# A change to a kernel

A Trainium2 kernel in raw Bass. Each change is traced through the code before it is run; then its result is given, and at the end why.

## The inputs

From the reference program:

~~~python
D_MODEL = 1024
BATCH = 1
SEQ = 256
DEPTH = 2
DEC_BATCH = 1
DEC_SEQ = 64
PAST_LEN = 128
CHUNK = 64
H_A = 4
DK_A = 128
DV_A = 128
CONV_W = 4
H_B = 4
DH_B = 64
BAND_CHUNKS = 8
REL_CLIP = 128
H_C = 4
DK_C = 64
DV_C = 64
ROPE_BASE = 10000.0
D_FF = 2816
EPS = 1e-6
NEG_INF = -1e30
MIX_A = H_A * DV_A
MIX_B = H_B * DH_B
MIX_C = H_C * DV_C
MIX = MIX_A + MIX_B + MIX_C
CONV_DIM = 2 * H_A * DK_A + H_A * DV_A
BAND = BAND_CHUNKS * CHUNK
IN_SIZES = (CONV_DIM, MIX_A, H_A, H_A, MIX_B, MIX_B, MIX_B, H_C * DK_C, H_C * DK_C, MIX_C, MIX_C)
IN_COLS = sum(IN_SIZES)
kernel_name = "hybrid_streaming_encoder_step"
_drawn_inputs = setup_inputs
def setup_inputs(seed: int = 0) -> dict:
    key = jax.random.key(seed)
    ks = jax.random.split(key, 32)
    f32 = jnp.float32
    nrm = lambda k, shape, scale: jax.random.normal(k, shape, f32) * scale
    band_len = min(BAND, PAST_LEN)
    dt = jnp.exp(jax.random.uniform(ks[20], (DEPTH, H_A), f32, math.log(1e-3), math.log(1e-1)))
    return {
        "x_prompt": nrm(ks[0], (BATCH, SEQ, D_MODEL), 1.0),
        "x_sample": nrm(ks[1], (DEC_BATCH, DEC_SEQ, D_MODEL), 1.0),
        "state_gdn": nrm(ks[2], (DEPTH, DEC_BATCH, H_A, DK_A, DV_A), DK_A ** -0.5),
        "state_conv": nrm(ks[3], (DEPTH, DEC_BATCH, CONV_W - 1, CONV_DIM), 1.0),
        "cache_band_k": nrm(ks[4], (DEPTH, DEC_BATCH, band_len, H_B, DH_B), 1.0),
        "cache_band_v": nrm(ks[5], (DEPTH, DEC_BATCH, band_len, H_B, DH_B), 1.0),
        "state_ret": nrm(ks[6], (DEPTH, DEC_BATCH, H_C, DK_C, DV_C), 0.5),
        "norm_ffn1": 1.0 + nrm(ks[7], (DEPTH, D_MODEL), 0.02),
        "w_ffn1_gate": nrm(ks[8], (DEPTH, D_MODEL, D_FF), D_MODEL ** -0.5),
        "w_ffn1_up": nrm(ks[9], (DEPTH, D_MODEL, D_FF), D_MODEL ** -0.5),
        "w_ffn1_down": nrm(ks[10], (DEPTH, D_FF, D_MODEL), D_FF ** -0.5),
        "norm_mix": 1.0 + nrm(ks[11], (DEPTH, D_MODEL), 0.02),
        "w_in": nrm(ks[12], (DEPTH, D_MODEL, IN_COLS), D_MODEL ** -0.5),
        "conv_w": nrm(ks[13], (DEPTH, CONV_W, CONV_DIM), CONV_W ** -0.5),
        "a_log": jnp.log(jax.random.uniform(ks[14], (DEPTH, H_A), f32, 1.0, 16.0)),
        "dt_bias": dt + jnp.log(-jnp.expm1(-dt)),
        "gdn_norm": 1.0 + nrm(ks[15], (DEPTH, DV_A), 0.02),
        "rel_bias": nrm(ks[16], (DEPTH, H_B, 2 * REL_CLIP + 1), 0.1),
        "w_out": nrm(ks[17], (DEPTH, MIX, D_MODEL), MIX ** -0.5),
        "norm_ffn2": 1.0 + nrm(ks[18], (DEPTH, D_MODEL), 0.02),
        "w_ffn2_gate": nrm(ks[19], (DEPTH, D_MODEL, D_FF), D_MODEL ** -0.5),
        "w_ffn2_up": nrm(ks[21], (DEPTH, D_MODEL, D_FF), D_MODEL ** -0.5),
        "w_ffn2_down": nrm(ks[22], (DEPTH, D_FF, D_MODEL), D_FF ** -0.5),
        "norm_final": 1.0 + nrm(ks[23], (D_MODEL,), 0.02),
    }
def setup_inputs(seed=0):
    import zlib
    import numpy as np
    out = dict(_drawn_inputs(seed))
    spreads = {}
    factors = {'norm_ffn1': 3.756,
     'gdn_norm': 22.617,
     'rel_bias': 23.104,
     'norm_ffn2': 5.332,
     'norm_final': 8.48,
     'cache_band_k': 3.996,
     'cache_band_v': 3.036}
    for name, (base, spread) in spreads.items():
        noise = np.random.default_rng([zlib.crc32(name.encode()), seed]).standard_normal(out[name].shape)
        drawn = base * np.exp(spread * noise) if base else spread * noise
        out[name] = jnp.asarray(drawn.astype(out[name].dtype))
    for name, factor in factors.items():
        out[name] = (out[name] * factor).astype(out[name].dtype)
    return out
~~~

## The kernel

This version passes the check below. Parts that the changes do not touch are left out, as marked.

~~~python
from contextlib import ExitStack
import math
import numpy as np
import concourse.bass as bass
from concourse import mybir
F32 = mybir.dt.float32
F32R = mybir.dt.float32r
ACT = mybir.ActivationFunctionType
ALU = mybir.AluOpType
AX_X = mybir.AxisListType.X
P = 128
DEPTH, D_MODEL, D_FF = 2, 1024, 2816
SEQ, DEC = 256, 64
T = SEQ + DEC
# ... lines 15 to 20 left out
H = 4
# ... lines 22 to 31 left out
RAW, SPLIT = 3, 2
# ... lines 33 to 41 left out
BUFFERS = ("vb", "kt", "aT", "Vt", "U", "Us", "Vn", "Ysb", "lm")
PAR_LOADS = 6
FIRST_CONSTS = 2 * P + 2
IN_UNITS = [("qb", 0, 2056), ("kb", 0, 2312), ("tail", 0, TAIL0), ("conv", 2, 512), ("conv", 3, 768),
            ("vb", 0, 2568), ("conv", 0, 0), ("conv", 1, 256), ("conv", 4, 1024), ("conv", 5, 1280),
# ... lines 47 to 50 left out
CONV_SEQ = [i for kind, i, _ in IN_UNITS if kind == "conv"]
CONV_POS = {i: at for at, i in enumerate(CONV_SEQ)}
PARTS = 4
HB, QB = 64, 32
LEVELS = {t: [s for s in (2, 4, 8, 16, 32, 64) if s < L] for t, (_, _, L) in enumerate(TILES)}
def work(text):
# ... lines 57 to 87 stand in the diff
lo:14:0 out:13 z:2:16 cqv:0 cqw:0 ctv:0 lo:14:1 conv:5:1 cqv:1 qd:1 cqw:1 z:0:64 z:1:64 lo:15:0 ctv:1 Rv:0 lo:15:1
kSv:1 Rv:1 qs:1 lo:16:0 lo:16:1 ctv:2 out:14 qs:2 qd:2 cqw:2 cqv:2 out:15 lo:17:0 og:0 kSv:2 lo:17:1 cmv:0 cmv:1 cg:0
gg:0 cg:1 og:1 gg:1 zg:0 zg:1 og:2 zg:2 Rv:2 Suv:1 lx res:0 Suv:2
""")
POOL_WORK = work("""
pad:2 pad:3 ug:1 pad:0 ug:0 last:3 pad:1 last:2 last:0 ug:2 pad:4 last:1 pad:5 last:4 sl:0 last:5 sl:1 sl:2 sl:3
sl:4 sl:5 sl:6 sl:7 store:r2 store:g1 store:btok store:lc store:r1 store:g2
# ... lines 95 to 100 left out
            seen[step[0]] = seen.get(step[0], 0) + 1
            out[step] = seen[step[0]]
    return out
RANK = ranks(PE_WORK, ACT_WORK, DVE_WORK, POOL_WORK)
SPLIT_ORDER = (4, 5, 6, 7, 0, 1, 2, 3)
# ... lines 106 to 112 stand in the diff
        if s == ("stat",):
            yield ("stat", 1)
        elif s[0] not in ("part", "proj", "tail"):
            yield s
    yield ("stat", 2)
# ... lines 118 to 124 left out
    return u + 1 - (u in (U_IN + TAIL + 1, U_IN + TAIL + 2, U_OUT + 3, U_OUT + 4))
def unit_cols(u):
    if u == U_IN + TAIL:
        return KD * QB
    return DOWN_K * P if any(u0 + 2 * NJ <= u < u0 + U_FFN for u0 in (U_FFN1, U_FFN2)) else SLOT
# ... lines 130 to 137 stand in the diff
    i = np.arange(P)
    f = np.float32
    parts = {}
    parts["ident"] = np.eye(P, dtype=f)
    parts["ones"] = np.ones((P, P), f)
    parts["eps"] = np.full((P, 1), EPS, f)
# ... lines 144 to 164 left out
    for L in (128, 64):
# ... lines 166 to 172 left out
def build(nc, x_prompt, x_sample, state_gdn, state_conv, cache_k, cache_v, state_ret, norm_ffn1, w_g1, w_u1, w_d1,
# ... lines 174 to 177 left out
    with ctx:
        def sb(name, shape, dt=F32):
            return ctx.enter_context(nc.sbuf_tensor(name, shape, dt))
        def sem(name):
            return ctx.enter_context(nc.semaphore(name))
# ... lines 183 to 194 left out
        rstd = sb("rstd", [P, T])
        par_all = sb("par_all", [P, DEPTH, NPAR])
        bias = sb("bias", [P, H, 256])
        ck = sb("ck", [P, 256])
        cv = sb("cv", [P, 256])
# ... lines 200 to 206 left out
        with ExitStack() as ffn:
            act_hi = ffn.enter_context(nc.sbuf_tensor("act_hi", [P, KF, T], F32R))
            act_lo = ffn.enter_context(nc.sbuf_tensor("act_lo", [P, KF, T], F32R))
            gs = ffn.enter_context(nc.sbuf_tensor("gs", [P, 2, T], F32))
# ... lines 211 to 219 left out
        with ExitStack() as mixed:
            mixed.enter_context(nc.sbuf_tensor("q_rows", [P, 4 * CW + 8], F32))
# ... lines 222 to 225 left out
        bq = sb("bq", [P, 2, T])
        bk = sb("bk", [P, 2, T])
        bv = sb("bv", [P, 2, T])
        vb0, kt0 = sb("vb0", [P, H, P]), sb("kt0", [P, H, P])
        gc = sb("gc", [P, 2, T])
# ... lines 231 to 238 stand in the diff
            return buf.rearrange("p h l -> p (h l)")[:, at:at + H * n].rearrange("p (h l) -> p h l", h=H)
        B = []
        for t in range(2):
            made = dict(vb0=vb0, kt0=kt0)
            if t == 1:
# ... lines 244 to 247 left out
            B.append({n: (made[f"{n}{t}"] if f"{n}{t}" in made else sb(f"{n}{t}", [P, H, P]))[:, :, :]
                      for n in "vb kt aT Vt U Us Vn".split()})
        B.append({n: sb(f"{n}2", [P, H, P])[:, :, :] for n in ("vb", "kt", "Vn")})
        B[2].update({n: sb(f"{n}2", [P, H, DEC])[:, :, :] for n in ("U", "lm", "aT", "Ysb")}, Us=B[0]["Us"],
                    Vt=square(B[2]["Vn"], H * DEC, DEC))
        B[1].update(lm=sb("lm1", [P, H, P])[:, :, :], Ysb=sb("Ysb1", [P, H, DEC])[:, :, :])
# ... lines 254 to 259 left out
        eD = [None, B[1]["Us"], square(early, H * P + H * DEC, DEC)]
# ... lines 261 to 271 left out
        osq, rno = (B[0][n].rearrange("p h l -> p (h l)") for n in ("Us", "Vn"))
# ... lines 273 to 275 left out
        oC = sb("oC", [P, 2, T])
        mx = sb("mx", [P, 3, 3, 2])
        pT0 = sb("pT", [P, 512])
        pT = [pT0, B[2]["kt"].rearrange("p h v -> p (h v)")]
        btk = sb("btk", [P, 3, 256])
        btv = sb("btv", [P, 3, 256])
        kcT = ck[:, :].rearrange("p (b t) -> p b t", b=2)
        ctk, ctv = ck, cv
# ... lines 284 to 287 left out
        def C(name, rows=P, cols=None):
            at, n = CAT[name]
            return cst[0:rows, at:at + (cols or n)]
# ... lines 291 to 310 left out
            def S(name, n):
                return marks[name], layer * PER_LAYER[name] + n
# ... lines 313 to 325 left out
        def small(key):
            return psum[:, 4 + USE[key][0], :]
# ... lines 328 to 337 left out
            def wait_filled(eng, key):
                k, n = use(key)
                eng.wait_ge(filled[k], n + 1)
# ... lines 341 to 344 left out
        class Engine:
# ... lines 346 to 352 left out
            def do(self, ins, name=None):
                if name is None:
                    self.done += 1
                    ins.then_inc(self.step, 1)
                    self.eng.wait_ge(self.step, self.done)
                    return
                self.counts[name] = self.counts.get(name, 0) + 1
                ins.then_inc(marks[name], 1)
                self.eng.wait_ge(marks[name], self.counts[name])
            def drain(self, ins, key):
                k, n = USE[key]
                ins.then_inc(drained[k], 1)
                self.eng.wait_ge(drained[k], self.layer * BANK_USES[k] + n + 1)
# ... lines 366 to 426 left out
                return pool.tensor_tensor(spare[:, n:n + 1], C("eps"), C("eps"), ALU.add)
# ... lines 428 to 434 left out
                pool.tensor_scalar(tmp[0:L, t, 0:L], C("ident", L, L), rs[0:L, t:t + 1], None, ALU.mult).then_inc(spread_rs, 1)
# ... lines 436 to 551 left out
        def _(pe):
# ... lines 553 to 636 left out
                in_turn(pe, 1, NJ, 0, gate_up)
                in_turn(pe, KD if last else 2, KD, 0 if last else 2, down)
            def turn_out(k):
                pe.wait_ge(END["hh_fin"], k + 1)
                for t, c0 in enumerate((0, P, T - P)):
# ... lines 642 to 648 stand in the diff
                    mm = pe.matmul(bank[0:L, h * width:(h + 1) * width], lhs(h), rhs(h), start=True, stop=True)
                fill(mm, key)
            def turn(out, src):
                n = src.shape[0]
                return pe.transpose(out, src, C("ident", n, n))
# ... lines 654 to 665 left out
            for layer in range(DEPTH):
# ... lines 667 to 676 left out
                for step in PE_WORK:
                    kind, t = step[0], (step[1] if len(step) > 1 else None)
                    if kind == "part":
                        part, s = step[2], slot_of(U_IN + t)
                        nb, parts, ks = 2, PARTS, KD // PARTS
                        if part == 0 and t >= 2:
                            pe.wait_ge(*S("unit_out", RANK["out", t - 2]))
# ... lines 684 to 702 left out
                    if kind == "tail":
                        pe.wait_ge(*S("unit_out", RANK["out", TAIL - 2]))
# ... lines 705 to 710 left out
                    if kind == "proj":
                        at = step[2]
                        if at == 0:
                            pe.wait_ge(lo_done, layer * UNITS + U_OUT + t + 1 + RAW)
                            pe.wait_ge(*S("unit_out", RANK["out", 14 + t]))
# ... lines 716 to 732 left out
                    if kind in PER_TILE:
                        c0, p0, L = TILES[t]
                        vb, kt, aT, Vt, U, Us, Vn, Ysb, lm = map(B[t].get, BUFFERS)
                        ug, vn = Us if t < 2 else square(Us, 0, DEC), vn_of[t]
# ... lines 737 to 743 left out
                    if kind == "ba":
                        pe.wait_ge(*S("unit_out", RANK["out", TAIL]))
# ... lines 746 to 749 left out
                    elif kind == "ss":
                        pe.wait_ge(*S("sq2_done", RANK["sq", t // 2]))
                        fill(pe.matmul(bank[:, 0:CW], C("ones"), tmp[:, (t + 4) % 8, :], start=True, stop=True), step)
                    elif kind == "dcol":
                        pe.wait_ge(*S("gates_done", 1))
                        for n, (_, _, L) in enumerate(TILES):
                            mm = pe.matmul(bank[0:L, H * n:H * n + H], C("utri", L, L), gt[0:L, G, n, :],
                                           start=True, stop=True)
                        fill(mm, step)
                    elif kind == "vt":
                        pe.wait_ge(*S("silu_done", max(RANK["silu", 4], RANK["silu", 5])))
                        for h in range(H):
                            mm = turn(bank[0:L, h * P:(h + 1) * P], qkv[:, 2 * H + h, p0:p0 + L])
                        fill(mm, step)
                    elif kind == "D":
                        pe.wait_ge(*S("spread", RANK["ug", t]))
# ... lines 766 to 778 stand in the diff
                    elif kind == "Y":
                        s = step[2]
                        if s == LEVELS[t][0]:
                            pe.wait_ge(*S("tri_done", RANK["W", t]))
                        else:
                            wait_drained(pe, ("Z", t, s // 2))
                        if s == HB:
                            pe.wait_ge(*S("assembled", RANK["as", t]))
                        for h in range(H):
                            cols = slice(h * QB, (h + 1) * QB)
                            if s == HB:
                                cols = slice(h * HB, (h + 1) * HB)
                                mm = pe.matmul(bank[HB:P, cols], U[0:HB, h, HB:P], joined(Vn)[:, h, :], start=True, stop=True)
# ... lines 792 to 798 left out
                    elif kind == "Z":
                        s = step[2]
                        wait_drained(pe, ("Y", t, s))
# ... lines 802 to 815 left out
                        else:
                            for h in range(H):
                                for r in quarters(L):
                                    mm = pe.matmul(bank[r, h * QB:(h + 1) * QB], Y32[r, h, :], Wt[r, h, :],
# ... lines 820 to 826 stand in the diff
                            pe.wait_ge(state_loaded, (layer + 1) * 32)
                        heads(step, L, P, k, lambda h: state[:, h, :])
                    elif kind == "vn":
                        wait_drained(pe, ("Z", t, LEVELS[t][-1]))
                        pe.wait_ge(*S("assembled", RANK["as", t]))
                        wait_drained(pe, ("kS", t) if t else ("vt", t))
                        heads(step, L, P, lambda h: Vt[0:L, h, 0:L], lambda h: vb[0:L, h, :])
                    elif kind == "o":
                        wait_drained(pe, ("vn", t))
                        wait_drained(pe, ("QK", t))
                        if t:
                            pe.wait_ge(*S("qs_done", RANK["qs", t]))
                        if t == 1:
                            wait_drained(pe, ("Su", 0))
# ... lines 841 to 847 left out
                    elif kind == "Su":
                        wait_drained(pe, ("kt", t))
                        wait_drained(pe, ("vn", t))
# ... lines 851 to 854 left out
                    elif kind == "btok":
                        pe.wait_ge(*S("unit_out", max(RANK["out", UNIT_OF[x, 0]] for x in ("kb", "vb"))))
# ... lines 857 to 865 left out
                    elif kind == "lc":
                        pe.wait_ge(*S("last_kept", 6))
# ... lines 868 to 870 left out
                    elif kind == "sA":
                        pe.wait_ge(*S("unit_out", max(RANK["out", UNIT_OF[x, 0]] for x in ("kb", "qb"))))
# ... lines 873 to 878 left out
                    elif kind == "sB":
                        pe.wait_ge(*S("unit_out", max(RANK["out", UNIT_OF[x, 0]] for x in ("kb", "qb"))))
# ... lines 881 to 894 left out
                    elif kind == "oB":
                        for i in range(2):
                            wait_drained(pe, ("pT", 2 * t + i))
                        for n in range(3):
                            wait_drained(pe, ("btok", n))
# ... lines 900 to 979 left out
        def _(act):
            A = act.activation
            def split_hi(layer, u):
# ... lines 983 to 989 left out
                ins = A(whi[:, slot_of(u), 0:n], raw[:, u % RAW, 0:n], ACT.Copy)
                ins.then_inc(hi_done, 1)
                act.wait_ge(hi_done, layer * UNITS + u + 1)
            def split_hi_half(layer, u, c, me):
# ... lines 994 to 996 left out
                if u == U_IN + TAIL:
                    ins = A(wt[:, :, :].rearrange("p k c -> p (k c)"), raw[:, u % RAW, 0:unit_cols(u)], ACT.Copy)
                else:
                    ins = A(whi[:, slot_of(u), cols], raw[:, u % RAW, cols], ACT.Copy)
# ... lines 1001 to 1114 left out
            for layer in range(DEPTH):
# ... lines 1116 to 1122 left out
                for step in ACT_WORK:
                    kind, t = step[0], (step[1] if len(step) > 1 else None)
                    if kind in PER_TILE:
                        c0, p0, L = TILES[t]
                        vb, kt, aT, Vt, U, Us, Vn, Ysb, lm = map(B[t].get, BUFFERS)
# ... lines 1128 to 1131 left out
                        vn = vn_of[t]
# ... lines 1133 to 1139 left out
                    elif kind == "hx":
# ... lines 1141 to 1144 left out
                        A(whi3[:, :], raw[:, u % RAW, :], ACT.Copy).then_inc(hi_done, 1)
# ... lines 1146 to 1148 left out
                    elif kind == "tap":
                        slot = 2 * (CONV_POS[t] % 2)
                        act.wait_ge(*S("unit_out", RANK["out", UNIT_OF["conv", t]]))
                        act.wait_ge(*S("state_kept", RANK["pad", t]))
# ... lines 1153 to 1156 left out
                    elif kind == "silu":
                        act.wait_ge(*S("conv_done", convs_done(t)))
# ... lines 1159 to 1162 left out
                    elif kind == "swap":
                        act.wait_ge(*S("unit_out", RANK["out", UNIT_OF[("qc", "kc")[t], 0]]))
# ... lines 1165 to 1170 left out
                    elif kind == "gx":
                        act.wait_ge(*S("gates_in", 1))
                        me.do(A(gt[:, AX:AX + 2], gt[:, AX:AX + 2], ACT.Exp, scale=-1.0))
                        me.do(A(ea[:, :], ea[:, :], ACT.Exp))
                        me.do(A(gt[:, AX:AX + 2], gt[:, AX:AX + 2], ACT.Ln, bias=C("ones")[:, 0:1]), "gates_act")
                    elif kind == "rn":
                        key, at = ("ss", t), (RANK[step] - 1) % 2
                        wait_filled(act, key)
                        if RANK[step] > 2:
                            act.wait_ge(*S("qk_normed", RANK[step] - 2))
                        me.drain(A(rn[:, at, :], small(key)[:, 0:CW], ACT.Ln, bias=C("eps")), key)
                        if t < H:
                            me.do(A(rn[:, at, :], rn[:, at, :], ACT.Exp, bias=C("qscale"), scale=-0.5), "rn_done")
                        else:
                            me.do(A(rn[:, at, :], rn[:, at, :], ACT.Exp, scale=-0.5), "rn_done")
                    elif kind == "ed":
                        act.wait_ge(*S("nd_done", 1))
                        me.do(A(gt[:, ED], gt[:, NDR], ACT.Exp, scale=-1.0), "ed_done")
# ... lines 1189 to 1202 stand in the diff
                        for h in range(H):
                            ins = A(kt[0:L, h, :], small(key)[0:L, h * P:(h + 1) * P], ACT.Copy, scale=lm[0:L, h, L - 1:L])
                            me.drain(ins, key) if h == H - 1 else me.do(ins)
# ... lines 1206 to 1212 stand in the diff
                        if step[2] == HB:
                            me.drain(A(Ysb[HB:P, :, 0:HB], flat(small(key)[HB:P]), ACT.Copy), key)
                            continue
                        for r, low in pairs_of(L):
                            ins = A(square(Ysb, 0, QB)[low], compact(small(key)[low]), ACT.Copy)
                            me.drain(ins, key) if low.stop == L else me.do(ins)
                    elif kind == "z":
                        key = ("Z", t, QB)
                        wait_filled(act, key)
                        if t < 2:
                            low = slice(QB, HB)
                            me.do(A(joined(Vn)[low, :, 0:QB], compact(small(key)[low], 1), ACT.Copy, scale=-1.0))
                        for r, low in pairs_of(L):
                            ins = A(Vt[r, :, low], compact(small(key)[r]), ACT.Copy, scale=-1.0)
                            me.drain(ins, key) if low.stop == L else me.do(ins)
                    elif kind == "as":
                        wait_drained(act, ("Z", t, QB // 2))
                        act.wait_ge(*S("spread", RANK["ug", t]))
                        for r in quarters(L):
                            if t < 2 and r.stop <= HB:
                                me.do(A(joined(Vn)[r, :, r], Wn[r, :, :], ACT.Copy))
                            me.do(A(Vt[r, :, r], Wt[r, :, :], ACT.Copy), "assembled" if r.stop == L else None)
                    elif kind == "vnv":
                        key = ("vn", t)
                        wait_filled(act, key)
                        if t == 1:
                            wait_filled(act, ("o", 0))
                            wait_filled(act, ("Su", 0))
                        elif t == 2:
                            wait_filled(act, ("Y", 1, HB))
                        me.drain(A(vn[0:L, :, :].rearrange("p h v -> p (h v)"), small(key)[0:L, :], ACT.Copy,
                                   scale=-1.0 if t else 1.0), key)
                    elif kind == "osq":
                        key = ("o", t)
                        wait_filled(act, key)
                        wait_filled(act, ("D", 2))
                        if t:
                            wait_filled(act, ("on", t - 1))
                        me.do(A(qkv[:, 0:H, p0:p0 + L], wide(small(key)), ACT.Copy))
                        me.drain(A(osq[:, 0:H * L], small(key)[:, 0:H * L], ACT.Square), key)
                    elif kind == "Suv":
                        key = ("Su", t)
                        wait_filled(act, key)
                        me.drain(A(pS[:, :, :].rearrange("p h v -> p (h v)"), small(key)[:, :], ACT.Copy), key)
                    elif kind == "rno":
                        key = ("on", t)
                        wait_filled(act, key)
                        if t:
                            act.wait_ge(*S("rno_used", RANK["og", t - 1]))
                        rsqrt(rno[:, 0:H * L], small(key)[:, 0:H * L], 1.0 / P, me, key, "gn_done")
                    elif kind == "btv":
# ... lines 1264 to 1266 left out
                        me.drain(A(btv[0:L, t, :], small(key)[0:L, 256:512], ACT.Copy), key)
                    elif kind == "bkv":
                        key = ("bkc",)
                        wait_filled(act, key)
                        me.drain(A(kcT[:, :, :].rearrange("p b t -> p (b t)"), small(key)[:, 0:256], ACT.Copy), key)
                    elif kind == "lcv":
                        key = ("lc",)
                        wait_filled(act, key)
                        me.drain(A(lastr[:, :], small(key)[0:2 * PAD * CB, 0:P], ACT.Copy), key)
                    elif kind == "ex":
                        p, i = t // 2, t % 2
                        act.wait_ge(*S("maxima", RANK["mx", p]))
                        for n, (rows, a, b) in enumerate(((P, 0, P), (P, P, 3 * P), (DEC, 384, 576))):
                            me.do(A(prob[0:rows, i, a:b], prob[0:rows, i, a:b], ACT.Exp, bias=mx[0:rows, 0, n, i:i + 1],
                                    accum_out=mx[0:rows, 1, n, i:i + 1]), "exps" if n == 2 else None)
                    elif kind == "pTv":
                        key = ("pT", t)
                        wait_filled(act, key)
                        if t >= 2:
                            wait_filled(act, ("oB", 0))
# ... lines 1287 to 1356 left out
        def _(dve):
# ... lines 1358 to 1368 left out
            def split_lo_half(layer, u, c, me):
# ... lines 1370 to 1376 left out
                if u == U_IN + TAIL:
                    gains = par_all[:, layer, R_MIX:R_MIX + KD][:, :, None].to_broadcast([P, KD, QB])
                    ins = V.tensor_tensor(wt[:, :, :], wt[:, :, :], gains, ALU.mult)
                else:
                    ins = V.tensor_tensor(wlo[:, s, cols], raw[:, u % RAW, cols], whi[:, s, cols].bitcast(F32), ALU.subtract)
# ... lines 1382 to 1448 left out
            def first_lo_part(k):
                done, value = (first_hi, k + 1) if k < KD - 1 else (hi_done, 1)
                dve.wait_ge(done, value)
                part = slice(k * 256, k * 256 + 256)
                done, value = (first_lo, k + 1) if k < KD - 1 else (lo_done, 1 + RAW)
                V.tensor_tensor(wlo[:, 0, part], raw[:, 0, part], whi[:, 0, part].bitcast(F32), ALU.subtract).then_inc(done, 1)
# ... lines 1455 to 1470 left out
            for layer in range(DEPTH):
# ... lines 1472 to 1478 left out
                def residual(d):
                    wait_products(layer, U_OUT + d)
                    x = xT[:, 2 * d:2 * d + 2, :]
                    me.do(V.tensor_tensor(x, psum[:, 2 - 2 * (d % 2):4 - 2 * (d % 2), 0:T], x, ALU.add), "x_out")
# ... lines 1483 to 1488 stand in the diff
                    if kind in PER_TILE:
                        c0, p0, L = TILES[t]
                        vb, kt, aT, Vt, U, Us, Vn, Ysb, lm = map(B[t].get, BUFFERS)
                        wide = lambda x: x[:, 0:H * L].rearrange("p (h l) -> p h l", h=H)
                        flat = lambda x: x[:, 0:H * HB].rearrange("p (h l) -> p h l", h=H)
                        compact = lambda x: x[:, 0:H * QB].rearrange("p (h l) -> p h l", h=H)
                        blocks = lambda name, r: C(name)[r, None, :].to_broadcast([r.stop - r.start, H, QB])
                    if kind == "lo":
# ... lines 1497 to 1499 left out
                    elif kind == "lx":
# ... lines 1501 to 1503 left out
                        for k0, k1, rows in LO3:
                            cols = slice(k0 * 2 * P, k1 * 2 * P)
                            ins = V.tensor_tensor(rows[:, 0:(k1 - k0) * 2 * P], raw[:, u % RAW, cols],
                                                  whi3[:, cols].bitcast(F32), ALU.subtract)
                            if k1 == KD:
                                ins.then_inc(lo_done, 1)
# ... lines 1510 to 1512 left out
                    elif kind == "out":
# ... lines 1514 to 1518 left out
                        if what == "conv":
                            slot = 2 * (CONV_POS[i] % 2)
                            if CONV_POS[i] >= 2:
                                dve.wait_ge(*S("last_kept", RANK["last", CONV_SEQ[CONV_POS[i] - 2]]))
# ... lines 1523 to 1527 left out
                            me.do(V.tensor_tensor(baT[:, :], src[:, 0, :], rstd[:, :], ALU.mult), "unit_out")
                        else:
                            if what == "z":
                                dve.wait_ge(*S("last_kept", 6))
# ... lines 1532 to 1534 left out
                            if what == "qc":
                                for h in range(H):
                                    wait_filled(dve, ("sA", h))
                                    wait_filled(dve, ("sB", h))
                            elif what in ("kc", "vc"):
                                for n in range(3):
                                    wait_filled(dve, ("btok", n))
                            me.do(V.tensor_tensor(dst, src, rows_of(2), ALU.mult), "unit_out")
                    elif kind == "conv":
                        dve.wait_ge(*S("tap0_done", RANK["tap", t]))
# ... lines 1545 to 1551 left out
                    elif kind == "g1":
# ... lines 1553 to 1556 left out
                        me.drain(V.tensor_copy(bac[0:DEC, 2, :], bank[0:DEC, 16:24]), key)
# ... lines 1558 to 1562 left out
                        me.do(V.tensor_tensor(gt[:, AX:AX + 2], gt[:, AX:AX + 2], gt[:, GX:GX + 2], ALU.max), "gates_in")
                    elif kind == "g2":
                        dve.wait_ge(*S("gates_act", 1))
                        me.do(V.tensor_tensor(gt[:, AX:AX + 2], gt[:, AX:AX + 2], gt[:, RX:RX + 2], ALU.add))
                        me.do(V.scalar_tensor_tensor(gt[:, G], gt[:, AX + 1], -1.0, per_tile(ea), ALU.mult, ALU.mult),
                              "gates_done")
                    elif kind == "ndc":
                        key = ("dcol",)
                        wait_filled(dve, key)
                        bank = small(key)
                        me.do(V.tensor_scalar(gt[:, NDR, 0:2], bank[:, 0:8].rearrange("p (t h) -> p t h", h=H), -1.0, None,
                                              ALU.mult))
                        me.drain(V.tensor_scalar(gt[0:DEC, NDR, 2], bank[0:DEC, 8:12], -1.0, None, ALU.mult), key)
                        me.do(V.tensor_tensor(gt[:, ND], gt[:, NDR], gt[:, AX], ALU.subtract), "nd_done")
                    elif kind == "nk":
                        at = (RANK["rn", t] - 1) % 2
                        dve.wait_ge(*S("rn_done", RANK["rn", t]))
                        me.do(V.tensor_tensor(qkv[:, t, :], qkv[:, t, :], rn[:, at, :], ALU.mult), "qk_normed")
                    elif kind == "lmx":
# ... lines 1582 to 1595 stand in the diff
                        wait_filled(dve, key)
                        me.drain(V.tensor_tensor(U[0:L, :, 0:L], wide(small(key))[0:L], lm[0:L, :, 0:L], ALU.mult), key)
                    elif kind == "W":
                        Wt, _ = both(Vn, L)
                        for r in quarters(L):
                            me.do(V.scalar_tensor_tensor(Wt[r, :, :], U[r, :, r], -1.0, blocks("level1", r), ALU.mult, ALU.mult))
                        me.do(V.tensor_tensor(Wt, Wt, blocks("block_ident", slice(0, L)), ALU.add))
                        me.do(V.transpose(*halves(Vn, L)), "tri_done")
                    elif kind == "y":
                        s, key = step[2], ("Y", t, step[2])
                        wait_filled(dve, key)
                        me.drain(V.tensor_tensor(square(Ysb, 0, QB)[0:L], compact(small(key)[0:L]),
                                                 blocks(f"below{s}", slice(0, L)), ALU.mult), key)
                    elif kind == "z":
                        s, key = step[2], ("Z", t, step[2])
                        wait_filled(dve, key)
                        if s == HB:
                            me.drain(V.tensor_scalar(Vt[0:HB, :, HB:P], flat(small(key)[0:HB]), -1.0, None, ALU.mult), key)
                        else:
                            turned, plain = halves(Vn, L)
                            me.do(V.tensor_tensor(plain, plain, small(key)[0:L, 0:H * QB], ALU.subtract))
                            me.drain(V.transpose(turned, plain), key)
                    elif kind == "aT":
                        key = ("QK", t)
                        dve.wait_ge(*S("lm_done", RANK["lm", t]))
                        wait_filled(dve, key)
                        me.drain(V.tensor_tensor(aT[0:L, :, 0:L], wide(small(key))[0:L], lm[0:L, :, 0:L], ALU.mult), key)
                    elif kind == "qs":
                        wait_filled(dve, ("QK", t))
                        dve.wait_ge(*S("eD_done", RANK["eD", t]))
                        q = qkv[:, 0:H, p0:p0 + L]
                        me.do(V.tensor_tensor(q, q, eD[t][:, :, 0:L], ALU.mult), "qs_done")
                    elif kind == "kSv":
                        key = ("kS", t)
                        wait_filled(dve, key)
                        wait_drained(dve, ("vt", t))
                        dve.wait_ge(*S("ed_done", 1))
                        for h in range(H):
                            ins = V.scalar_tensor_tensor(vb[0:L, h, :], small(key)[0:L, h * P:(h + 1) * P],
                                                         gt[0:L, ED, t, h:h + 1], vb[0:L, h, :], ALU.mult, ALU.subtract)
                            me.drain(ins, key) if h == H - 1 else me.do(ins)
                    elif kind == "Suv":
# ... lines 1638 to 1640 left out
                        wait_filled(dve, ("kS", t))
                        wait_filled(dve, ("o", t))
                        for h in range(H):
                            ins = V.scalar_tensor_tensor(state[:, h, :], state[:, h, :], edl[:, t, h:h + 1],
                                                         small(key)[:, h * P:(h + 1) * P], ALU.mult, ALU.add)
                            me.drain(ins, key) if h == H - 1 else me.do(ins)
                    elif kind == "og":
                        dve.wait_ge(*S("gn_done", RANK["rno", t]))
                        wait_drained(dve, ("o", t))
                        wait_drained(dve, ("kt", 0))
# ... lines 1651 to 1656 left out
                    elif kind == "sAv":
                        key = ("sA", t)
                        if t >= 2:
                            wait_filled(dve, ("pT", t - 2))
# ... lines 1661 to 1665 left out
                        me.drain(V.scalar_tensor_tensor(rows[:, P:384], bank[:, P:384], 0.125, bias[:, t, :], ALU.mult,
# ... lines 1667 to 1726 left out
                    elif kind == "Rv":
# ... lines 1728 to 1732 left out
                        else:
                            wait_filled(dve, ("oC", t))
                            for b in range(2):
                                ins = V.scalar_tensor_tensor(rstate[:, b, :], rstate[:, b, :], C(f"gl{L}")[:, b:b + 1],
# ... lines 1737 to 1783 left out
        args.append(nc.dram_tensor(name, a.shape, mybir.dt.from_np(a.dtype), kind="ExternalInput").ap())
# ... lines 1785 to 1789 left out
~~~

## The check

Each version is built for the chip and then run in the instruction-level simulator with its race detector on. The run must end, and the outputs must be finite and agree with the reference within bounds. A version can fail by a data race, a semaphore race, a deadlock, NaN or inf, wrong values, a read of memory that it has not written, or a refusal by the build. The simulator fills memory that was never written with NaN and refuses most reads of bytes that still belong to an earlier tile.

## Change 1, to the kernel above

~~~diff
--- before.py
+++ after.py
@@ -57,31 +57,31 @@
     return [tuple(int(x) if x.isdigit() else x for x in word.split(":")) for word in text.split()]
 PE_WORK = work("""
 part:0:0 part:0:1 stat part:0:2 bkc part:0:3 part:1:0 part:1:1 part:1:2 part:1:3 tail part:3:0 ba part:3:1 part:3:2
-part:3:3 part:4:0 sB:0 sB:1 sA:0 sA:1 part:4:1 part:4:2 part:4:3 part:5:0 dcol part:5:1 ss:4 part:5:2 ss:5 part:5:3
-part:6:0 part:6:1 ss:6 D:1 D:0 part:6:2 ss:7 part:6:3 part:7:0 part:7:1 btok:0 part:7:2 pT:0 pT:1 part:7:3 D:2
-part:8:0 part:8:1 part:8:2 part:8:3 G:2 btok:1 G:1 G:0 part:9:0 part:9:1 ss:0 btok:2 oB:0 part:9:2 Y:2:2 Y:0:2
-part:9:3 Z:0:2 Z:2:2 Y:1:2 ss:1 part:10:0 sB:2 sB:3 sA:2 sA:3 Y:2:4 Y:0:4 Z:1:2 part:10:1 kt:0 part:10:2 Z:0:4 Y:1:4
-Z:2:4 part:10:3 part:11:0 ss:2 part:11:1 ss:3 pT:2 pT:3 Y:0:8 Z:1:4 part:11:2 QK:2 part:11:3 Y:2:8 Y:1:8 oB:1 Z:0:8
-QK:0 part:12:0 part:12:1 Z:1:8 Y:0:16 Z:2:8 part:12:2 QK:1 part:12:3 Z:0:16 Y:1:16 part:13:0 Y:2:16 Z:1:16 Y:0:32
-Y:1:32 Z:0:32 Z:2:16 part:13:1 part:13:2 part:13:3 ctok:0 cqk:0 cqx:0 part:14:0 Z:1:32 Y:2:32 oC:0 Y:0:64 Y:1:64
-part:14:1 cqk:1 cqx:1 Z:1:64 Z:0:64 R:0 part:14:2 ctok:1 vt:0 part:14:3 vt:2 vn:0 oC:1 Su:0 vt:1 o:0 R:1 kS:1
-part:15:0 on:0 lc vn:1 part:15:1 ctok:2 part:15:2 part:15:3 cqk:2 cqx:2 o:1 kS:2 oC:2 Z:2:32 on:1 proj:0:0 cm:0 cm:1
-vn:2 proj:1:0 cv:0 cv:1 proj:0:1 o:2 proj:1:1 kt:1 kt:2 on:2 R:2 proj:0:2 proj:1:2 proj:0:3 proj:1:3 Su:1 proj:1:4
-proj:0:4 proj:0:5 proj:0:6 proj:1:5 proj:1:6 proj:0:7 proj:1:7 Su:2
+part:3:3 part:4:0 sB:0 sB:1 sA:0 sA:1 part:4:1 part:4:2 part:4:3 part:5:0 dcol part:5:1 part:5:2 part:5:3 part:6:0
+part:6:1 D:1 D:0 part:6:2 part:6:3 part:7:0 part:7:1 btok:0 part:7:2 pT:0 pT:1 part:7:3 D:2 part:8:0 part:8:1 part:8:2
+part:8:3 G:2 btok:1 G:1 G:0 part:9:0 part:9:1 ss:0 btok:2 oB:0 part:9:2 Y:2:2 Y:0:2 part:9:3 Z:0:2 Z:2:2 Y:1:2 ss:1
+part:10:0 sB:2 sB:3 sA:2 sA:3 Y:2:4 Y:0:4 Z:1:2 part:10:1 kt:0 part:10:2 Z:0:4 Y:1:4 Z:2:4 part:10:3 part:11:0 ss:2
+part:11:1 ss:3 pT:2 pT:3 Y:0:8 Z:1:4 part:11:2 QK:2 part:11:3 Y:2:8 Y:1:8 oB:1 Z:0:8 QK:0 part:12:0 part:12:1 Z:1:8
+Y:0:16 Z:2:8 part:12:2 QK:1 part:12:3 Z:0:16 Y:1:16 part:13:0 Y:2:16 Z:1:16 Y:0:32 Y:1:32 Z:0:32 Z:2:16 part:13:1
+part:13:2 part:13:3 ctok:0 cqk:0 cqx:0 part:14:0 Z:1:32 Y:2:32 oC:0 Y:0:64 Y:1:64 part:14:1 cqk:1 cqx:1 Z:1:64 Z:0:64
+R:0 part:14:2 ctok:1 vt:0 part:14:3 vt:2 vn:0 oC:1 Su:0 vt:1 o:0 R:1 kS:1 part:15:0 on:0 lc vn:1 part:15:1 ctok:2
+part:15:2 part:15:3 cqk:2 cqx:2 o:1 kS:2 oC:2 Z:2:32 on:1 proj:0:0 cm:0 cm:1 vn:2 proj:1:0 cv:0 cv:1 proj:0:1 o:2
+proj:1:1 kt:1 kt:2 on:2 R:2 proj:0:2 proj:1:2 proj:0:3 proj:1:3 Su:1 proj:1:4 proj:0:4 proj:0:5 proj:0:6 proj:1:5
+proj:1:6 proj:0:7 proj:1:7 Su:2
 """)
 ACT_WORK = work("""
-hi:1:0 hi:1:1 hi:2:0 rstd hi:3:0 hi:3:1 hi:4:0 bkv hi:4:1 hi:5:0 tap:2 hi:5:1 gx silu:2 hi:6:0 sq:2 tap:3 hi:6:1 ex:0
-ex:1 rn:4 silu:3 sq:3 hi:7:0 rn:5 rn:6 eD:1 hi:7:1 hi:8:0 rn:7 tap:0 btv:0 pTv:0 pTv:1 hi:8:1 eD:2 hi:9:0 silu:0 lm:1
-tap:1 hi:9:1 lm:2 sq:0 btv:1 lm:0 btv:2 oBv:0 rn:0 hi:10:0 hi:10:1 tap:4 ed rn:1 silu:1 hi:11:0 ex:2 ex:3 hi:11:1
-ktv:0 sq:1 rn:2 hi:12:0 rn:3 pTv:2 pTv:3 hi:12:1 swap:0 hi:13:0 hi:13:1 oBv:1 tap:5 swap:1 y:0:32 silu:4 z:0:32
-hi:14:0 hi:14:1 y:1:32 as:1 as:0 z:1:32 hi:15:0 y:2:32 y:0:64 y:1:64 oCv:0 silu:5 vtv:0 as:2 hi:15:1 vtv:2 vnv:0 oCv:1
-hi:16:0 Suv:0 sh:0 vtv:1 osq:0 sh:1 rno:0 hi:16:1 lcv gs vnv:1 hi:17:0 hi:17:1 osq:1 zs oCv:2 z:2:32 rno:1 csq:0 csq:1
-vnv:2 crn:0 crn:1 sh:2 osq:2 sh:3 rno:2 ktv:1 sh:4 sh:5 sh:6 sh:7 ktv:2 hx
+hi:1:0 hi:1:1 hi:2:0 rstd hi:3:0 hi:3:1 hi:4:0 bkv hi:4:1 hi:5:0 tap:2 hi:5:1 gx silu:2 hi:6:0 tap:3 hi:6:1 ex:0 ex:1
+silu:3 hi:7:0 eD:1 hi:7:1 hi:8:0 tap:0 btv:0 pTv:0 pTv:1 hi:8:1 eD:2 hi:9:0 silu:0 kn lm:1 tap:1 hi:9:1 lm:2 sq:0
+btv:1 lm:0 btv:2 oBv:0 rn:0 hi:10:0 hi:10:1 tap:4 ed rn:1 silu:1 hi:11:0 ex:2 ex:3 hi:11:1 ktv:0 sq:1 rn:2 hi:12:0
+rn:3 pTv:2 pTv:3 hi:12:1 swap:0 hi:13:0 hi:13:1 oBv:1 tap:5 swap:1 y:0:32 silu:4 z:0:32 hi:14:0 hi:14:1 y:1:32 as:1
+as:0 z:1:32 hi:15:0 y:2:32 y:0:64 y:1:64 oCv:0 silu:5 vtv:0 as:2 hi:15:1 vtv:2 vnv:0 oCv:1 hi:16:0 Suv:0 sh:0 vtv:1
+osq:0 sh:1 rno:0 hi:16:1 lcv gs vnv:1 hi:17:0 hi:17:1 osq:1 zs oCv:2 z:2:32 rno:1 csq:0 csq:1 vnv:2 crn:0 crn:1 sh:2
+osq:2 sh:3 rno:2 ktv:1 sh:4 sh:5 sh:6 sh:7 ktv:2 hx
 """)
 DVE_WORK = work("""
 lo:1:0 lo:1:1 out:0 lo:2:0 lo:3:0 lo:3:1 out:1 out:2 lo:4:0 g1 lo:4:1 out:3 lo:5:0 conv:2:0 conv:2:1 sBv:0 sBv:1 sAv:0
-sAv:1 g2 mx:0 out:4 lo:5:1 conv:3:1 lo:6:0 conv:3:0 lo:6:1 pr:0 ndc nk:4 nk:5 lo:7:0 out:5 lmx:0 out:6 lo:7:1 lmx:1
-lo:8:0 conv:0:0 conv:0:1 out:7 nk:6 nk:7 lo:8:1 lo:9:0 lmx:2 lo:9:1 U:1 U:0 U:2 W:1 W:2 W:0 nk:0 y:2:2 conv:1:0 y:0:2
+sAv:1 g2 mx:0 out:4 lo:5:1 conv:3:1 lo:6:0 conv:3:0 lo:6:1 pr:0 ndc lo:7:0 out:5 lmx:0 out:6 lo:7:1 lmx:1 lo:8:0
+conv:0:0 conv:0:1 out:7 lo:8:1 lmx:2 kd:2 kd:1 kd:0 lo:9:0 lo:9:1 U:1 U:0 U:2 W:1 W:2 W:0 nk:0 y:2:2 conv:1:0 y:0:2
 out:8 lo:10:0 z:0:2 conv:1:1 z:2:2 y:1:2 nk:1 lo:10:1 sBv:2 sBv:3 sAv:2 sAv:3 lo:11:0 y:2:4 z:1:2 y:0:4 mx:1 z:0:4
 out:9 z:2:4 lo:11:1 y:1:4 conv:4:0 nk:2 nk:3 pr:1 y:0:8 z:1:4 out:10 aT:2 lo:12:0 y:2:8 conv:4:1 z:0:8 y:1:8 aT:0
 out:11 lo:12:1 y:0:16 z:1:8 lo:13:0 z:2:8 rotv:0 z:0:16 y:1:16 aT:1 out:12 y:2:16 z:1:16 lo:13:1 conv:5:0 rotv:1
@@ -106,7 +106,7 @@
 LO_SLOT = {4: 6, 5: 7, 6: 0, 7: 1, 0: 2, 1: 3, 2: 4, 3: 5}
 PER_TILE = ("vt", "D", "G", "QK", "kt", "Y", "Z", "kS", "vn", "o", "Su", "on", "btok", "ctok", "cqk", "cqx", "oC", "R",
             "eD", "lm", "y", "as", "ktv", "vtv", "vnv", "osq", "Suv", "rno", "btv", "oCv", "ug",
-            "lmx", "U", "W", "z", "aT", "qs", "kSv", "og", "zg", "ctv", "cqv", "cqw", "qd", "Rv")
+            "lmx", "kd", "U", "W", "z", "aT", "qs", "kSv", "og", "zg", "ctv", "cqv", "cqw", "qd", "Rv")
 def small_uses():
     yield ("stat", 0)
     for s in PE_WORK:
@@ -130,8 +130,8 @@
 PER_LAYER = dict(hh_f1=8, hl_f1=8, sq_f1=0, sum_f1=0, hh_mix=8, hl_mix=8, sq_mix=8, sum_mix=7, hh_f2=8, hl_f2=8, sq_f2=4,
                  sum_f2=4, o_hi_done=8, o_lo_done=8, rstd_done=3, gate_normed=22, gate_silu=22, gate_scaled=22,
                  product=22, act_hi_done=22, act_lo_done=22, x_ffn1=8, x_out=4, x_ffn2=8, hi_half=16, lo_half=16,
-                 unit_out=16, pads_zero=1, state_kept=6, tap0_done=6, conv_done=12, last_kept=6, silu_done=6, sq2_done=4,
-                 rn_done=8, qk_normed=8, gates_in=1, gates_act=1, gates_done=1, nd_done=1, ed_done=1, spread=3, eD_done=2,
+                 unit_out=16, pads_zero=1, state_kept=6, tap0_done=6, conv_done=12, last_kept=6, silu_done=6, sq2_done=2,
+                 rn_done=4, qk_normed=4, ss_done=3, kn_done=1, gates_in=1, gates_act=1, gates_done=1, nd_done=1, ed_done=1, spread=3, eD_done=2,
                  lm_done=3, tri_done=3, assembled=3, qs_done=2, gn_done=3, rno_used=3, z_done=1, gated=3, maxima=2, exps=4, probs=2,
                  rope_done=2, swapped=2, qd_done=2, oc_sq=2, cn_done=2, gc_done=1, c_gated=2, bias_masked=1)
 def constants():
@@ -231,8 +231,8 @@
         lastc = sb("lastc", [P, 2, PAD, CB])
         lastr = sb("lastr", [2 * PAD * CB, P])
         bac = sb("bac", [P, 3, 8])
-        gt = sb("gt", [P, 10, 3, H])
-        GX, AX, RX, G, NDR, ND, ED = 0, 2, 4, 6, 7, 8, 9
+        gt = sb("gt", [P, 13, 3, H])
+        GX, AX, RX, G, NDR, ND, ED, KS, KL, KN = 0, 2, 4, 6, 7, 8, 9, 10, 11, 12
         rn = sb("rn", [P, 2, CW])
         edl = sb("edl", [P, 3, H])
         def square(buf, at=0, n=P):
@@ -642,7 +642,7 @@
                     mm = turn(psum[:, Y_BANKS[2 * t + k // 4], (k % 4) * P:(k % 4 + 1) * P], yg[:, k, c0:c0 + P])
                 mm.then_inc(END["y_turned"], 1)
             halves_of_rows = (slice(0, 64), slice(64, 128))
-            keys_normed = max(RANK["nk", h] for h in range(H, 2 * H))
+            keys_ready = max(RANK["silu", 2], RANK["silu", 3])
             def heads(key, L, width, lhs, rhs):
                 bank = small(key)
                 for h in range(H):
@@ -766,13 +766,14 @@
                         fill(pe.matmul(bank[:, 0:H * L].rearrange("p (h l) -> p h l", h=H), C("ones", L),
                                        ug[0:L, :, 0:L], start=True, stop=True), step)
                     elif kind == "G":
-                        pe.wait_ge(*S("qk_normed", keys_normed))
+                        pe.wait_ge(*S("silu_done", keys_ready))
                         heads(step, L, L, k, k)
                     elif kind == "QK":
-                        pe.wait_ge(*S("qk_normed", 8))
+                        pe.wait_ge(*S("silu_done", keys_ready))
+                        pe.wait_ge(*S("qk_normed", H))
                         heads(step, L, L, k, q)
                     elif kind == "kt":
-                        pe.wait_ge(*S("qk_normed", keys_normed))
+                        pe.wait_ge(*S("silu_done", keys_ready))
                         for h in range(H):
                             mm = turn(bank[0:L, h * P:(h + 1) * P], k(h))
                         fill(mm, step)
@@ -820,7 +821,7 @@
                                                    start=True, stop=True)
                         fill(mm, step)
                     elif kind == "kS":
-                        pe.wait_ge(*S("qk_normed", keys_normed))
+                        pe.wait_ge(*S("silu_done", keys_ready))
                         if t == 1:
                             wait_drained(pe, ("Su", 0))
                         else:
@@ -1189,14 +1190,18 @@
                     elif kind == "eD":
                         key = ("D", t)
                         wait_filled(act, key)
-                        if t == 2:
-                            for h in range(H, 2 * H):
-                                wait_filled(act, ("ss", h))
                         me.do(A(edl[:, t, :], wide(small(key))[:, :, L - 1], ACT.Exp))
                         me.do(A(eD[t], wide(small(key)), ACT.Exp), "eD_done")
                     elif kind == "lm":
                         wait_drained(act, ("D", t))
-                        me.do(A(lm[0:L, :, 0:L], lm[0:L, :, 0:L], ACT.Exp), "lm_done")
+                        for h in range(H):
+                            me.do(A(lm[0:L, h, 0:L], lm[0:L, h, 0:L], ACT.Exp, bias=gt[0:L, KL, t, h:h + 1]),
+                                  "lm_done" if h == H - 1 else None)
+                    elif kind == "kn":
+                        act.wait_ge(*S("ss_done", 3))
+                        me.do(A(gt[:, KS], gt[:, KS], ACT.Ln, bias=C("eps")))
+                        me.do(A(gt[:, KN], gt[:, KS], ACT.Exp, scale=0.5))
+                        me.do(A(gt[:, KL], gt[:, KS], ACT.Copy, scale=-1.0), "kn_done")
                     elif kind == "ktv":
                         key = ("kt", t)
                         wait_filled(act, key)
@@ -1206,7 +1211,9 @@
                     elif kind == "vtv":
                         key = ("vt", t)
                         wait_filled(act, key)
-                        me.drain(A(vb[0:L, :, :].rearrange("p h v -> p (h v)"), small(key)[0:L, :], ACT.Copy), key)
+                        for h in range(H):
+                            ins = A(vb[0:L, h, :], small(key)[0:L, h * P:(h + 1) * P], ACT.Copy, scale=gt[0:L, KN, t, h:h + 1])
+                            me.drain(ins, key) if h == H - 1 else me.do(ins)
                     elif kind == "y":
                         key = ("Y", t, step[2])
                         wait_filled(act, key)
@@ -1483,6 +1490,7 @@
                 me.do(V.memset(up[:, :, 0:PAD], 0.0), "pads_zero")
                 me.do(V.memset(bac[:, :, :], 0.0))
                 me.do(V.memset(gt[:, NDR], 0.0))
+                me.do(V.memset(gt[:, KS], 1.0))
                 me.do(V.memset(mx[:, :, :, :], 1.0))
                 for step in DVE_WORK:
                     kind, t = step[0], (step[1] if len(step) > 1 else None)
@@ -1582,14 +1590,18 @@
                         key = ("D", t)
                         if t:
                             dve.wait_ge(*S("eD_done", RANK["eD", t]))
-                        if t == 0:
-                            for h in range(H, 2 * H):
-                                wait_filled(dve, ("ss", h))
                         wait_filled(dve, key)
                         for h in range(H):
                             ins = V.scalar_tensor_tensor(lm[0:L, h, 0:L], small(key)[0:L, h * L:(h + 1) * L],
                                                          gt[0:L, ND, t, h:h + 1], C("future", L, L), ALU.add, ALU.add)
                             me.drain(ins, key) if h == H - 1 else me.do(ins)
+                    elif kind == "kd":
+                        wait_filled(dve, ("G", t))
+                        for h in range(H):
+                            me.do(V.scalar_tensor_tensor(U[0:L, h, 0:L], small(("G", t))[0:L, h * L:(h + 1) * L], 1.0,
+                                                         C("ident", L, L), ALU.mult, ALU.mult,
+                                                         accum_out=gt[0:L, KS, t, h:h + 1]),
+                                  "ss_done" if h == H - 1 else None)
                     elif kind == "U":
                         key = ("G", t)
                         dve.wait_ge(*S("lm_done", RANK["lm", t]))
~~~

### Trace

1. Hunks in order.
 - Work lists: `ss:4..7` leave PE; `sq:2 sq:3 rn:4..7` leave ScalarE and `kn` enters after `silu:0`; `nk:4..7` leave VectorE, and `kd:2 kd:1 kd:0` enter after `lmx:2`.
 - `PER_TILE` gains `kd`.
 - `PER_LAYER`: `sq2_done`=2, `rn_done`=4, `qk_normed`=4, new `ss_done`=3 and `kn_done`=1.
 - `gt` grows from 10 to 13 groups (KS, KL, KN).
 - `keys_ready` comes from `silu`; G, QK, kt and kS wait on it.
 - `eD` loses its `ss` waits; `lm` gets a per-head bias; `kn` is new.
 - `vtv` scales by KN per head.
 - KS is memset to 1.0.
 - `lmx` loses its `ss` waits; `kd` is new.

2. Counts. Remaining `sq` steps: `sq:0`, `sq:1`, so 2. `rn:0..3` and `nk:0..3` give 4 each. `ss` waits on `RANK["sq", t // 2]`: 1 for heads 0,1 and 2 for heads 2,3. `at = (RANK["rn", t] - 1) % 2` runs 0,1,0,1, and `rn:2` waits `qk_normed` at 1. `kd` raises `ss_done` once per tile, at `h == H - 1`: 3 per layer, and `kn` waits `S("ss_done", 3)`, so 3 and then 6. QK waits `qk_normed` at H = 4. All agree. `kn_done` has no printed waiter but the one in `me.do`, which is harmless. The construction of `marks` is left out.

3. Are keys ready when G reads them? K heads are qkv 4..7, written by `silu:2` and `silu:3`; ScalarE's order is silu 2, 3, 0, 1, 4, 5, so ranks 1 and 2 and `keys_ready` = 2. `S("silu_done", 2)` covers all four heads, and no later printed step rewrites K: `osq` writes only `qkv[:, 0:H]`. Closed.

4. Algebra. Row j of `lm` is the key index, since G and QK use `k` as the stationary operand. Before, with unit keys, the unknown x satisfied x_i = v_i − decayed k̂_i·S − Σ (k̂_i·k̂_j) d_ij β_j x_j. Put w_i = |k_i| x_i. Then w_i = |k_i| v_i − k_i·S − Σ (k_i·k_j)/|k_j|² d β_j w_j.
 - `vtv` gives |k_i| v_i by KN.
 - kS with raw k gives k_i·S.
 - U needs row factor 1/|k_j|²: `KL = -ln(ks+eps)` is added inside the exponent.
 - aT uses (q·k_j)/|k_j|² w_j = (q·k̂_j) x_j, correct.
 - `ktv` scales by `lm[0:L, h, L - 1:L]`, which carries 1/|k_j|², so Su is correct.
 `exp(0.5 ln(ks+eps))` is the inverse of the old `exp(-0.5 ln(ss+eps))`. The final unit is unchanged, as no consumer of w remains without the factor. For t = 0 the sign `1.0` and `vb` straight from `vtv` are consistent too.

5. Does `kd` yield |k_j|²? The product with `ident` leaves G[j,j] at column j, and `accum_out` receives the row's reduction, to `gt[0:L, KS, t, h:h+1]`. A sum gives the squared norm. Would a product reduction give 0? The DVE skill page describes accumulator outputs but does not name this instruction's reduction; no printed line settles it. A residual doubt stays. Operands are legal: one tensor in PSUM, one in SBUF, fp32 output in SBUF, immediate 1.0.

6. Uninitialised bytes. `kd:2` writes KS only on rows 0..63 of tile 2, while `kn` reads `gt[:, KS]` on all 128 rows. `V.memset(gt[:, KS], 1.0)` precedes the loop over steps and is waited for by `me.do`. So rows 64..127 hold 1.0, Ln is near 0, KN near 1: finite. KL and KN are written whole before `lm:1` and `vtv:0` on the same engine, each with a completion wait. In layer 1 the memset overwrites KS after layer 0's `kn`, because VectorE's U waits `lm_done`, which follows `kn` on ScalarE.

7. `lm`: four activations in place, biases [L,1]; the first three wait on the private step, the fourth raises `lm_done`. So `lm_done` rises once per tile, in order 1, 2, 0, matching the ranks. Masked entries stay hugely negative after adding KL. `lmx` produces them and `wait_drained(act, ("D", t))` orders that.

8. Scratch use of U. `kd` writes `U[0:L, h, 0:L]` earlier than the `U` step. Which reader could still hold it? The previous layer's PE reads, at `Y:t:64` and as `vn` at `o` and `Su`, precede this layer's G in PE order, and the Trainium skill's TensorE page says matmuls complete in program order; `wait_filled(dve, ("G", t))` then orders them. U0 and U2 are plain `sb` tensors. U1 may come from `made`, whose lines are left out. The same engine then overwrites U at step `U` after `me.do`'s wait, with the bank still undrained, so the second read of G is good.

9. Small banks. The bank rule is left out, but four fewer uses shift later ones by 4, so a rotation over four banks keeps every bank from `btok:0` on; only D:1 and D:0 move. On that rotation: dcol 0, D1 1, D0 2, btok0 3, pT0 0, pT1 1, D2 2, G2 3, btok1 0, G1 1, G0 2, ss0 3, btok2 0, oB0 1, Y:2:2 2.

10. Deadlock around the tight places. pT1 needs D1 drained by `lmx:1`; VectorE reaches it past `out:6` (part:6:3, already issued) and `lo:7:1`; `lmx:1` needs `eD:1`, which sits on ScalarE before `hi:7:1`. D2 needs `lmx:0`, earlier still. G0 needs D2 drained by `lmx:2`, which precedes the `kd` steps and needs `eD:2`, after `hi:8:1`; no cycle.
 `kd:2` needs G2, which follows part:8:3, needing `lo:8:1`, already before `lmx:2`. G1 needs `pTv:1`, before `hi:8:1`. So `kd:0` completes without `lo:9`.
 `kn` waits `kd:0`; the path before it, `hi:9:0 silu:0`, needs `conv:0:1`, before `kd` on VectorE. Then `lm:1`, `tap:1` (`out:7` done), `hi:9:1`, which releases `lo:9:1`; then U:1, U:0 after `lm:0`. ScalarE reaches `lm:0` past `sq:0` and `btv:1`, whose `btok:1` precedes G:1. ss:0 needs G2 drained by U:2, which waits `lm:2`; that is earlier than `lm:0`. Acyclic.

11. Removed waits in `eD` (t = 2) and `lmx` (t = 0). Were they needed for tmp? `ss:4..7` read tmp slots 0..3 by `(t + 4) % 8`; those reads and their writers `sq:2`, `sq:3` are gone. The surviving `sq` steps feed slots 4..7. Earlier tmp reads by the `stat` matmuls precede D on PE, and both steps still do `wait_filled` on D. The placement of `early` and `lm0` is left out, but the waits match only the removed readers.

12. `vtv` splits into four PSUM reads: three with private waits, the last drains. `vn:0` waits `("vt", 0)` drained, and `kSv` waits it for t = 1 and 2, so all heads are in. The scale is a [L,1] SBUF pointer, which ScalarE accepts.

13. Space: `gt` grows 3·12·4 = 144 bytes per partition and two semaphores may be added; totals cannot be formed.

14. Weighing. No certain fault was found. The riskiest new access is `kd`'s diagonal through `accum_out` into scratch U, ordered by `wait_filled(dve, ("G", t))` and handed on by `S("ss_done", 3)`; its reduction and U1's placement are the remaining doubts. The rescaling is carried through every consumer, so the forecast is a pass.

Verdict before the run: it passes the check (chance of passing: 80 in 100).

### Result

The version passed the check.

## Why change 1 passed

A near version deadlocked:

~~~text
DeadlockException: Deadlock detected!
simulate(): machine quiescent with 16 timeline(s) still parked — deadlock:
  core 0 I-11178: parked on SemWait { wait: SyncWait { sync_type: semaphore, id: 103, ant_name: Some("hi_done"), wait_mode: sem_ge_imm, wait_value: Some(48), wait_reg: None }, receive_overhead_ns: 7 }
  core 0 I-156: parked on SemWait { wait: SyncWait { sync_type: semaphore, id: 104, ant_name: Some("lo_done"), wait_mode: sem_ge_imm, wait_value: Some(51), wait_reg: None }, receive_overhead_ns: 0 }
[cut]
~~~

From that version to this one:

~~~diff
--- before.py
+++ after.py
@@ -82,5 +82,5 @@
 lo:1:0 lo:1:1 out:0 lo:2:0 lo:3:0 lo:3:1 out:1 out:2 lo:4:0 g1 lo:4:1 out:3 lo:5:0 conv:2:0 conv:2:1 sBv:0 sBv:1 sAv:0
 sAv:1 g2 mx:0 out:4 lo:5:1 conv:3:1 lo:6:0 conv:3:0 lo:6:1 pr:0 ndc lo:7:0 out:5 lmx:0 out:6 lo:7:1 lmx:1 lo:8:0
-conv:0:0 conv:0:1 out:7 lo:8:1 lo:9:0 lmx:2 lo:9:1 kd:2 kd:1 kd:0 U:1 U:0 U:2 W:1 W:2 W:0 nk:0 y:2:2 conv:1:0 y:0:2
+conv:0:0 conv:0:1 out:7 lo:8:1 lmx:2 kd:2 kd:1 kd:0 lo:9:0 lo:9:1 U:1 U:0 U:2 W:1 W:2 W:0 nk:0 y:2:2 conv:1:0 y:0:2
 out:8 lo:10:0 z:0:2 conv:1:1 z:2:2 y:1:2 nk:1 lo:10:1 sBv:2 sBv:3 sAv:2 sAv:3 lo:11:0 y:2:4 z:1:2 y:0:4 mx:1 z:0:4
 out:9 z:2:4 lo:11:1 y:1:4 conv:4:0 nk:2 nk:3 pr:1 y:0:8 z:1:4 out:10 aT:2 lo:12:0 y:2:8 conv:4:1 z:0:8 y:1:8 aT:0
~~~

The easiest break is the new two-way handshake between ScalarE and VectorE. `kn` on ScalarE waits `act.wait_ge(*S("ss_done", 3))`, and the third increment comes from `kd:0`, last of `kd:2 kd:1 kd:0`. On ScalarE `kn` stands before the second half of unit 9: `hi:9:0 silu:0 kn lm:1 tap:1 hi:9:1`. So VectorE must finish all three `kd` steps before anything that needs `hi:9:1`. The line `lo:8:1 lmx:2 kd:2 kd:1 kd:0 lo:9:0 lo:9:1` does that.

The near version had `lo:9:0 lmx:2 lo:9:1 kd:2 kd:1 kd:0`. There `lo:9:1` needs `hi:9:1`, `hi:9:1` stands behind `kn`, and `kn` needs `kd:0` behind `lo:9:1`: a cycle of two in-order queues. The message shows one instruction parked on `hi_done` at 48 and one on `lo_done` at 51. With `RAW` = 3 in the `lo_done` counts, 48 + 3 = 51 is the same unit. The first is likely VectorE at `lo:9:1`, the second another waiter for that unit's low half; the message names no engine, and the lines of `lo` are left out.

The rule comes from the code: each list is walked in order and waits block it. Moving `lo:9:0` matters little, since `hi:9:0` precedes `kn`.

On a chip. No chip run of this version is shown, and a pass in the simulator leaves that open.

The trace in hindsight. The forecast was right. Step 10 decided it: "`kd:0` completes without `lo:9`", then `kn`, `lm:1`, `tap:1`, "`hi:9:1`, which releases `lo:9:1`". That is the exact edge that the near version closes into a cycle.

One slip: step 8 names a read at `Y:t:64` for every tile, but `LEVELS` stops at 32 for tile 2, whose last such step is `Y:2:32`; the order it argues still holds. Recounted: `ss_done` 3 per layer, `silu` ranks 1 and 2 for the keys, `rn:2` waiting at 1, tmp slots 0..3 for the removed `ss`, and 3·3·4·4 = 144 bytes.

Step 9 rested on a guessed rotation over four banks, and the bank edges of step 10 with it. Step 8 left U1's placement open, step 11 that of `early`, and step 13 the space total. The pass settles these for the simulator and build, and step 5's doubt as far as it matters: `accum_out` there leaves the diagonal entry, as a sum of the row would (a maximum would too, the other entries being 0).

To carry over. When a change adds a wait from one in-order engine to another and the two already feed each other by halves of a unit, list what each runs before the new wait and its last increment, and check that no step ahead of the increment needs something behind the wait.
